# A change to a kernel

A Trainium2 kernel in raw Bass. Each change is traced through the code before it is run; then its result is given, and at the end why.

## The inputs

From the reference program:

~~~python
D_MODEL = 1024
BATCH = 1
SEQ = 512
DEPTH = 2
CHUNK = 64
MIX_WIDTH = D_MODEL
ATT_HEADS = 8
ATT_HEAD_DIM = 64
ATT_WIDTH = ATT_HEADS * ATT_HEAD_DIM
LEFT_CHUNKS = 8
BAND = (LEFT_CHUNKS + 1) * CHUNK
REL_CLIP = 256
RET_HEADS = 4
RET_HEAD_DIM = 128
RET_WIDTH = RET_HEADS * RET_HEAD_DIM
SPLIT_WIDTHS = (ATT_WIDTH, ATT_WIDTH, ATT_WIDTH, ATT_WIDTH,
                RET_WIDTH, RET_WIDTH, RET_WIDTH, RET_WIDTH)
IN_WIDTH = sum(SPLIT_WIDTHS)
EPS = 1e-6
ROPE_BASE = 10000.0
NEG_INF = -1e30
DEPTH_2 = 1
D_MIX = D_MODEL
N_MIXERS = 4
GROUP_W = D_MIX // N_MIXERS
HEAD_DIM = 64
N_HEADS_GROUP = GROUP_W // HEAD_DIM
QK_SCALE = HEAD_DIM ** -0.5
POOL_WINDOWS = (2, 4, 8, 16)
POOL_CH = GROUP_W // len(POOL_WINDOWS)
MAX_WINDOW = 16
RWKV_DECAY_LORA = 64
RWKV_A_LORA = 64
RWKV_GATE_LORA = 128
RWKV_COLS = 3 * GROUP_W + RWKV_DECAY_LORA + RWKV_A_LORA + RWKV_GATE_LORA
RWKV_GN_EPS = 64e-5
GLA_GATE_LORA = 16
GLA_GATE_TAU = 16.0
GLA_COLS = 4 * GROUP_W + GLA_GATE_LORA
def setup_inputs(seed=0):
    out = dict(first_inputs(seed))
    for name, value in second_inputs(seed + 1).items():
        if name != "x":
            out[name + "_2"] = value
    return out
def setup_inputs(seed=0):
    import zlib
    import numpy as np
    out = dict(_drawn_inputs(seed))
    spreads = {}
    factors = {'rel_bias': 6.771,
     'pool_b_2': 8.0,
     'rwkv_w2_2': 2.879,
     'rwkv_k_k_2': 15.825,
     'rwkv_ln_w_2': 2.683,
     'rwkv_ln_b_2': 29.314}
    for name, (base, spread) in spreads.items():
        noise = np.random.default_rng([zlib.crc32(name.encode()), seed]).standard_normal(out[name].shape)
        drawn = base * np.exp(spread * noise) if base else spread * noise
        out[name] = __import__('jax').numpy.asarray(drawn.astype(out[name].dtype))
    for name, factor in factors.items():
        out[name] = (out[name] * factor).astype(out[name].dtype)
    return out
~~~

## The kernel

This version passes the check below. Parts that the changes do not touch are left out, as marked.

~~~python
import math
from contextlib import ExitStack
import concourse.bass as bass
import numpy as np
from concourse import mybir
F32 = mybir.dt.float32
F32R = mybir.dt.float32r
I32 = mybir.dt.int32
ALU = mybir.AluOpType
ACT = mybir.ActivationFunctionType
AX_X = mybir.AxisListType.X
P = 128
SEQ = 512
D = 1024
KT = D // P
TT = SEQ // P
# ... lines 17 to 20 left out
EPS = 1e-6
GN_EPS = 64e-5
# ... lines 23 to 25 left out
G = 256
UNIT = 1024
RAW = 4
SPLIT = 3
# ... lines 30 to 32 left out
ROUND = 12582912.0
COLS = {}
# ... lines 35 to 42 left out
MIXER = {"same_head": (0, 128), "before": (128, 128), "upto": (256, 128), "pairs": (384, 7 * 128),
         "pairs_ts": (384 + 896, 128), "restart": (1408, 512), "inv_count": (1920, 1024)}
N_MIXER = 1920
class Queue:
# ... lines 47 to 49 left out
    def wait(self, *tokens):
        for token in tokens:
            if token is None:
                continue
            sem, value = token
            if value > self.waited.get(sem, 0):
                self.waited[sem] = value
                self.steps.append(lambda eng, s=sem, v=value: eng.wait_ge(s, v))
    def do(self, emit, *tokens):
        self.wait(*tokens)
        if self.chained:
            self.wait(self.now())
        self.count += 1
        self.steps.append(lambda eng: emit(eng).then_inc(self.sem, 1))
        return (self.sem, self.count)
    def quiet(self, emit, *tokens):
        self.wait(*tokens)
        self.steps.append(emit)
    def dma(self, emit, sem, value, *tokens):
        self.wait(*tokens)
        self.steps.append(lambda eng: emit(eng).then_inc(sem, 16))
        return (sem, value)
    def now(self):
        return (self.sem, self.count) if self.count else None
# ... lines 74 to 76 left out
def unit_order(t):
    order = []
    for n in range(2):
        order += [t["w_qk"][n, f] for f in range(8)]
        order += [t["w_tok"][n, g, u] for g in range(6) for u in range(4)]
        order += [t["w_out"][n, f] for f in range(KT)]
    def feed_forward(which):
        units = [t["w_ffn_in"][which, f] for f in range(2 * FT)]
        return units + [t["w_ffn_out"][which, f][:, a:min(a + UNIT, D_FF)]
                        for f in range(KT) for a in range(0, D_FF, UNIT)]
    def mixer_tiles(*tiles):
        return [t["w_mix_f"][f] for f in tiles]
    def mixer_group(g):
        return [t["w_mix_tok"][g, u] for u in range(4)]
    order += feed_forward(0)
    order += mixer_tiles(0, 1)
    order += mixer_tiles(10, 12, 11, 13) + mixer_group(0)
# ... lines 94 to 100 stand in the diff
        def sbuf(name, shape, dt=F32):
            return ctx.enter_context(nc.sbuf_tensor(f"sb_{name}", shape, dt))
        def sem(name):
            return ctx.enter_context(nc.semaphore(name))
        pe, dve, act, pool, sp = (Queue(sem(f"done_{n}"), n in ("dve", "act", "pool")) for n in ("pe", "dve", "act", "pool", "sp"))
        class Region:
            def __init__(self, at, end):
                self.at, self.end = -(-at // 32) * 32, end
            def room(self, name, *shape, dt=F32):
                names[name] = names.get(name, 0) + 1
                size = -(-int(np.prod(shape)) * 4 // 32) * 32
                assert self.at + size <= self.end, (name, self.at + size, self.end)
                h = nc.alloc_sbuf_tensor_at(f"sb_{name}_{names[name]}", [P, *shape], dt, offset=self.at)
                self.at += size
                return h[(slice(None),) * (1 + len(shape))]
        names = {}
        stay = Region(nc.sbuf_base, nc.sbuf_usable_end // 32 * 32)
        x = stay.room("x", KT, SEQ)
        raw = stay.room("raw", RAW, UNIT)
        w_high = stay.room("w_high", SPLIT, UNIT, dt=F32R)
        w_low = stay.room("w_low", SPLIT, UNIT, dt=F32R)
        cols = stay.room("cols", N_COLS)
        shared = stay.room("shared", N_SHARED)
        ones = stay.room("ones", P)
        square = stay.room("square", 2, SEQ)
        inv_rms = stay.room("inv_rms", SEQ)
# ... lines 127 to 134 stand in the diff
        banks = [ctx.enter_context(nc.psum_tensor(f"bank{i}", [P, 512], F32)) for i in range(BANKS)]
        def col(name, i, rows=slice(0, P)):
            at = COLS[name][0] + i
            return cols[rows, at:at + 1]
        ident = shared[:, 0:128]
        bank_free = [[] for _ in range(BANKS)]
        turn = [0]
        held = set()
        def take():
            while True:
                i = turn[0] % BANKS
                turn[0] += 1
                if i not in held:
                    return i
        def psum_group(i, out, pairs, *tokens):
            pe.wait(*bank_free[i])
            pe.wait(*tokens)
            for n, (lhsT, rhs) in enumerate(pairs):
                first, last = n == 0, n == len(pairs) - 1
                emit = (lambda e, o=out, l=lhsT, r=rhs, f=first, z=last:
                        e.matmul(o, l, r, start=f, stop=z))
                if last:
                    return pe.do(emit)
                pe.quiet(emit)
        def transposes(i, blocks, *tokens):
            pe.wait(*bank_free[i])
            pe.wait(*tokens)
            for n, (out, in_) in enumerate(blocks):
                emit = lambda e, o=out, a=in_: e.transpose(o, a, ident)
                if n == len(blocks) - 1:
                    return pe.do(emit)
                pe.quiet(emit)
# ... lines 167 to 169 left out
        order = unit_order(t)
        loaded, parts, used = [], [], [0]
        def load_unit():
            n = len(loaded)
            dram, slot = order[n], n % RAW
            dst = raw[:, slot, 0:dram.shape[-1]]
            loaded.append((dst, sp.dma(lambda e: e.dma_start(dst, dram), raw_sem[slot],
                                       16 * (n // RAW + 1), raw_free[slot])))
        def split_unit():
            n = len(parts)
            src, token = loaded[n]
            width, slot = src.shape[-1], n % SPLIT
            high, low = w_high[:, slot, 0:width], w_low[:, slot, 0:width]
            rounded = copy_act(high, src, token, split_free[slot])
# ... lines 184 to 187 left out
        def next_unit():
            n = used[0]
            used[0] += 1
            while len(parts) < min(n + SPLIT, len(order)):
                split_unit()
            return n % SPLIT, parts[n]
        def three_passes(out, w, v, first, last):
            for n, (a, b) in enumerate(((w[0], v[0]), (w[0], v[1]), (w[1], v[0]))):
                yield (lambda e, a=a, b=b, f=(first and n == 0), z=(last and n == 2):
                       e.matmul(out, a, b, start=f, stop=z))
        def run_products(slot, emits):
            for emit in emits[:-1]:
                pe.quiet(emit)
            split_free[slot] = pe.do(emits[-1])
            return split_free[slot]
        def feature_major(n_units, k_tiles, rhs, *tokens):
            i, k = take(), 0
            pe.wait(*bank_free[i])
            pe.wait(*tokens)
            for _ in range(n_units):
                slot, (high, low, ready) = next_unit()
                pe.wait(ready)
                emits = []
# ... lines 211 to 217 left out
        def token_major(*tokens):
            out = [take() for _ in range(TT)]
            held.update(out)
            for i in out:
                pe.wait(*bank_free[i])
            pe.wait(*tokens)
            for u in range(KT // 2):
                slot, (high, low, ready) = next_unit()
                pe.wait(ready)
                emits = []
# ... lines 228 to 245 left out
        def fence():
            ends = [q.now() for q in (pe, dve, act, pool)]
            for q in (dve, act, pool):
                q.wait(*ends)
# ... lines 250 to 252 left out
        def copy_act(out, in_, *tokens, func=ACT.Identity, scale=1.0, bias=0.0, accum=None):
            return act.do(lambda e: e.activation(out, in_, func, bias=bias, scale=scale,
                                                 accum_out=accum), *tokens)
        def tt(q, out, a, b, op, *tokens):
            return q.do(lambda e: e.tensor_tensor(out, a, b, op), *tokens)
        def ts(q, out, a, s1, s2, op0, op1, *tokens):
            return q.do(lambda e: e.tensor_scalar(out, a, s1, s2, op0, op1), *tokens)
        def stt(out, a, s, b, op0, op1, *tokens):
            return dve.do(lambda e: e.scalar_tensor_tensor(out=out, in0=a, scalar=s, in1=b, op0=op0,
                                                           op1=op1), *tokens)
        def recip(out, in_, *tokens):
            return dve.do(lambda e: e.reciprocal(out, in_), *tokens)
        def split_from_bank(high, low, i, *tokens):
            src = banks[i][:, :]
            if len(high.shape) == 3:
                src = src.rearrange("p (f c) -> p f c", c=P)
            rounded = copy_act(high, src, *tokens)
# ... lines 270 to 273 left out
        for i in range(2):
            src, half = t["xT"][:, 4 * i:4 * i + 4, :], x[:, 4 * i:4 * i + 4, :]
            act.dma(lambda e, s=src, h=half: e.dma_start(h, s), x_sem[i], 16)
        x_loaded = [(x_sem[i], 16) for i in range(2)]
        fixed = [(cols, t["cols"]), (shared, t["shared"]), (positions, t["positions"])]
        for out, src in fixed:
            pool.dma(lambda e, o=out, s=src: e.dma_start(o, s), fixed_sem, 0)
        fixed_done = (fixed_sem, 16 * len(fixed))
        ones_set = dve.do(lambda e: e.memset(ones[:, :], 1.0))
        for _ in range(RAW):
            load_unit()
        for q in (pe, dve, act, pool):
            q.wait(fixed_done)
        pe.wait(ones_set)
        square_free = [None, None]
        norm_bank = [None]
        def start_norm():
            norm_bank[0] = take()
            held.add(norm_bank[0])
        def square_in(f, *tokens):
            return copy_act(square[:, f % 2, :], x[:, f, :], *tokens, *square_free,
                            func=ACT.Square)
        def add_square(f, squared):
            b = norm_bank[0]
            if f == 0:
                pe.wait(*bank_free[b])
            pe.wait(squared)
            for tile in range(TT):
                emit = (lambda e, tile=tile: e.matmul(
                    banks[b][:, tile:tile + 1], square[:, f % 2, tile * P:(tile + 1) * P],
                    ones[:, 0:1], start=(f == 0 and tile == 0), stop=(f == KT - 1),
                    skip_group_check=True))
                if tile == TT - 1:
                    square_free[f % 2] = pe.do(emit)
                else:
                    pe.quiet(emit)
        def finish_norm():
            b = norm_bank[0]
            root = copy_act(inv_rms_t, banks[b][:, 0:TT], square_free[(KT - 1) % 2], dve.now(),
# ... lines 313 to 315 left out
            side = recip(inv_rms_t, inv_rms_t, root)
# ... lines 317 to 324 left out
        def gained(f, gain, *tokens):
            high = copy_act(xg_high[:, f, :], x[:, f, :], *tokens, scale=col(gain, f))
            return stt(xg_low[:, f, :], x[:, f, :], col(gain, f), xg_high[:, f, :].bitcast(F32), ALU.mult,
                       ALU.subtract, high)
        def first_norm(gain):
            start_norm()
            xg_done = None
# ... lines 332 to 340 left out
        def output_product(n_units, rhs, k_tiles, factor, next_gain, *tokens):
            pending = None
            start_norm()
            xg_done = None
            for f in range(KT):
                i, done = feature_major(n_units, k_tiles, rhs, *tokens)
                if pending:
                    add_square(*pending)
                added = stt(x[:, f, :], banks[i][:, :], factor, x[:, f, :], ALU.mult, ALU.add, done)
                bank_free[i] = [added]
                pending = (f, square_in(f, added))
                if next_gain:
                    xg_done = gained(f, next_gain, added, pe_used_xg[0])
            add_square(*pending)
            return xg_done
        pe_used_xg = [None]
        pos_f = small[:, 0:TT]
        TWO_PI = 2 * math.pi
# ... lines 359 to 361 left out
        ready = dve.do(lambda e: e.tensor_copy(pos_f, positions[:, :]))
        first = phase()
# ... lines 364 to 367 left out
        made = ts(dve, turns, angle, 1.0 / TWO_PI, ROUND, ALU.mult, ALU.add, made)
        made = ts(dve, turns, turns, ROUND, None, ALU.subtract, ALU.bypass, made)
        for part in (part1, part2, part3):
            made = stt(angle, turns, -part, angle, ALU.mult, ALU.add, made)
        made = ts(dve, angle, angle, math.pi * (1 - 1e-7), -math.pi * (1 - 1e-7), ALU.min, ALU.max, made)
# ... lines 373 to 564 left out
        rms_done, _ = finish_norm()
        made = {}
# ... lines 567 to 600 left out
        def over_tiles(ap, n=TT):
            return ap.unsqueeze(1).to_broadcast([P, n, ap.shape[-1]])
        def mixers(xg_ready):
# ... lines 604 to 615 left out
            for out, src in loads:
                pool.dma(lambda e, o=out, s=src: e.dma_start(o, s), mixer_sem, 0)
            mixer_in = (mixer_sem, 16 * len(loads))
            for q in (pe, dve, act, pool):
                q.wait(mixer_in)
            def table(name):
                at, n = MIXER[name]
                return mixer[:, at:at + n]
# ... lines 624 to 657 left out
            def to_token(y, f, y_tile, *tokens):
                i = take()
                done = transposes(i, [(banks[i][:, tile * P:(tile + 1) * P],
                                       y[:, tile, f * P:(f + 1) * P]) for tile in range(TT)], *tokens)
                return split_from_bank(y_high[:, y_tile, :], y_low[:, y_tile, :], i, done)
# ... lines 663 to 666 left out
            def halves(ap, m, right, dims="p (n c) -> p n c"):
                v = ap.rearrange(dims, c=2 * m) if "t" not in dims else ap.rearrange(dims, t=TT, c=2 * m)
                at = slice(m, 2 * m) if right else slice(0, m)
                return v[:, :, at] if len(v.shape) == 3 else v[:, :, :, at]
            def pairs(m):
                n = LEVELS.index(m)
                return table("pairs")[:, n * P:(n + 1) * P]
# ... lines 674 to 688 left out
            def linear_attention(name, y, fill):
# ... lines 690 to 758 left out
                for half in range(2):
                    i = take()
                    for tile in (2 * half, 2 * half + 1):
                        for h in range(4):
# ... lines 763 to 768 left out
                            if tile >= 2:
                                for key in range(2):
                                    at = 256 + key * 256 + (tile - 2) * P
                                    products.append((far[:, h, at:at + P], v2[:, key, v_cols]))
                            at = (tile % 2) * G + h * 64
                            done = psum_group(i, banks[i][:, at:at + 64], products, *scores_done,
                                              v_done[name])
                    o_done = copy_act(y[:, 2 * half:2 * half + 2, :],
                                      banks[i][:, :].rearrange("p (a b) -> p a b", b=G), done)
                    bank_free[i] = [o_done]
                squares = E2[0].rearrange("p a b -> p (a b)").rearrange("p (a b) -> p a b", b=G)
                tt(dve, squares, y, y, ALU.mult, o_done, e_free[0])
                width = G if name == "hgrn" else 64
# ... lines 782 to 785 left out
                root = copy_act(ms, ms, reduced, func=ACT.Sqrt, scale=1.0 / width, bias=EPS)
                recip(ms, ms, root)
                tt(dve, split(y), split(y), ms.unsqueeze(2).to_broadcast([P, n_norms, width]), ALU.mult)
                tt(dve, y, y, over_tiles(rows[:, 0 if name == "hgrn" else 3, :]), ALU.mult)
# ... lines 790 to 809 left out
            q2, k2, c2, _ = operands["hgrn"]
            low = E2[0]
# ... lines 812 to 829 left out
            def gla_steps():
                q2, k2, c2, _ = operands["gla"]
# ... lines 832 to 843 left out
                for f in range(2):
# ... lines 845 to 847 left out
                    low = ts(dve, c2[:, f, :], banks[i][:, :], col("gla_b", f), 0.0, ALU.add, ALU.min, done)
# ... lines 849 to 855 left out
            values_h, others = value_steps("hgrn", ACT.Sigmoid), gla_steps()
# ... lines 857 to 877 left out
            values_g, projections = value_steps("gla", ACT.Silu), rwkv_steps()
# ... lines 879 to 891 left out
            kkE, rE, bI, kI = (free_xg.room(n, 2, SEQ) for n in ("kkE", "rE", "bI", "kI"))
            tokA = free_xg.room("tokA", TT, 512)
            tokB = free_xg.room("tokB", TT, 512)
            kept_bytes = 2 * 4 * 2 * SEQ
            last = Region(stay.end - kept_bytes, stay.end)
            g_tok = last.room("g_tok", TT, G)
            eB = last.room("eB", 2, SEQ)
# ... lines 899 to 912 left out
            for half in range(2):
# ... lines 914 to 918 left out
                g_done = copy_act(g_tok[:, 2 * half:2 * half + 2, :],
# ... lines 920 to 924 left out
            before = tt(dve, tmp, cum, sigma, ALU.subtract)
# ... lines 926 to 931 left out
            for f in range(2):
                i = take()
                done = psum_group(i, banks[i][:, :], [(same_head, kI[:, f, :])], sq)
                floored = ts(dve, kI[:, f, :], banks[i][:, :], 1e-24, None, ALU.max, ALU.bypass, done)
                bank_free[i] = [floored]
            root = copy_act(kI, kI, floored, func=ACT.Sqrt)
            recip(kI, kI, root)
            tt(dve, kk, kk, kI, ALU.mult)
            tt(dve, kkE, kk, tmp, ALU.mult, exps)
            tt(dve, bI, kk, a_gate, ALU.mult)
            tt(dve, bI, bI, eI, ALU.mult)
            for f in range(2):
                ts(dve, tmp[:, f, :], a_gate[:, f, :], 1.0, col("rwkv_k_a", f), ALU.subtract, ALU.mult)
                stt(rk[:, f, :], tmp[:, f, :], 1.0, rk[:, f, :], ALU.add, ALU.mult)
                stt(sigma[:, f, :], rr[:, f, :], col("rwkv_r_k", f), rk[:, f, :], ALU.mult, ALU.mult)
            tt(dve, kI, rk, eI, ALU.mult)
            scaled = tt(dve, rE, rr, eB, ALU.mult)
            for tile in range(TT):
                c = slice(tile * P, (tile + 1) * P)
                for out, (a, b) in ((tokA, (kkE, kI)), (tokB, (bI, rv))):
                    i = take()
                    done = transposes(i, [(banks[i][:, n * P:(n + 1) * P], s[:, n % 2, c])
                                          for n, s in enumerate((a, a, b, b))], scaled)
                    tok_done = copy_act(out[:, tile, :], banks[i][:, :], done)
                    bank_free[i] = [tok_done]
            bonus = small[:, 112:128]
            i = take()
            for tile in range(TT):
                for f in range(2):
                    at = 4 * tile + 2 * f
                    done = psum_group(i, banks[i][:, at:at + 2],
                                      [(sigma[:, f, tile * P:(tile + 1) * P], same_head[:, 0:P:64])], scaled)
            bonus_done = copy_act(bonus, banks[i][:, 0:16], done)
# ... lines 965 to 1063 stand in the diff
                                      [(W2T[:, tile, f, 64 * (c % 2):64 * (c % 2) + 64], S[:, f, :])],
                                      s_done, w2_done)
                u_done = stt(U[r, tile, :], banks[i][r, 0:G], -1.0, W1[r, tile, :], ALU.mult, ALU.add, done,
                             w1_done)
                bank_free[i] = [u_done]
                if c % 2 == 0:
                    o_bank = take()
# ... lines 1071 to 1079 stand in the diff
                        lo, hi = slice(f * P, (f + 1) * P), slice(G + f * P, G + (f + 1) * P)
                        done = psum_group(i, banks[i][:, lo],
# ... lines 1082 to 1092 stand in the diff
                                 v=tokB[:, tile, v_cols]:
                                 e.matmul(o, l, v, start=False, stop=False, skip_group_check=True))
                        done = pe.do(lambda e, o=banks[o_bank][:, o_cols], l=M_rb[:, h, m_cols],
                                     v=U[:, tile, o_cols]:
                                     e.matmul(o, l, v, start=False, stop=True, skip_group_check=True))
# ... lines 1098 to 1134 stand in the diff
        rms_done, _ = finish_norm()
        out_sem = sem("out_stored")
        sent = [0]
        def send(f, token):
            sent[0] += 1
            sp.dma(lambda e: e.dma_start(t["outT"][:, f, :], x[:, f, :]), out_sem, 0, token)
        apply_norm("norm_final", send, rms_done)
        sp.wait((out_sem, 16 * sent[0]))
        block = ctx.enter_context(nc.Block())
# ... lines 1144 to 1148 left out
def constants():
    f32 = np.float32
    shared = np.zeros((P, N_SHARED), f32)
    shared[:, 0:128] = np.eye(P)
    lin = np.linspace(0.0, 1.0, RET_DIM // 2, dtype=f32)
    shared[:, 128:192] = (f32(1.0) / np.power(f32(10000.0), lin)).astype(f32)
    j, i = np.arange(P)[:, None], np.arange(SEQ)[None, :]
    decays = np.zeros((P, RET_HEADS, SEQ), f32)
    for h in range(RET_HEADS):
        log_g = np.log1p(-(2.0 ** (-5.0 - h)))
        decays[:, h] = np.where(i // CHUNK >= j // CHUNK, RET_DIM ** -0.5 * np.exp(np.abs(i - j) * log_g), 0)
    r, c = np.arange(P)[:, None], np.arange(P)[None, :]
    mixer = np.zeros((P, N_MIXER + 1024), f32)
    def put(name, a):
        at, n = MIXER[name]
        mixer[:, at:at + n] = a.reshape(a.shape[0], n)
# ... lines 1165 to 1167 left out
    pair = lambda m, s, t: ((s // (2 * m) == t // (2 * m)) & (s // m % 2 == 0) & (t // m % 2 == 1))
    put("pairs", np.stack([pair(m, r, c) for m in LEVELS], 1).astype(f32))
    put("pairs_ts", pair(1, c, r).astype(f32))
    tokens = np.arange(SEQ)
# ... lines 1172 to 1176 left out
def layouts(inputs):
    a = {k: np.asarray(v) for k, v in inputs.items()}
    def tiles(w, m=P):
        k, n = w.shape
        return w.reshape(k // P, P, n // m, m).transpose(2, 1, 0, 3).reshape(n // m, P, -1)
    def groups(w):
        k, n = w.shape
        return w.reshape(k // 256, 2, P, n // 512, 512).transpose(3, 0, 2, 1, 4).reshape(
            n // 512, k // 256, P, 1024)
    out = {"xT": a["x"][0].T.reshape(KT, P, SEQ).transpose(1, 0, 2),
           "positions": a["positions"].astype(np.int32).reshape(TT, P).T}
    w_in = a["w_in"]
    out["w_qk"] = np.stack([tiles(w[:, 0:1024]) for w in w_in])
    order = (4, 5, 2, 3, 6, 7)
    out["w_tok"] = np.stack([np.concatenate([groups(w[:, 512 * g:512 * g + 512]) for g in order])
                             for w in w_in])
    out["w_out"] = np.stack([tiles(w) for w in a["w_out"]])
    r = a["rel_bias"]
    distance = np.arange(P)[:, None] + (SEQ - P) - np.arange(SEQ)[None, :]
    strips = r[:, :, np.clip(distance, -CLIP, CLIP) + CLIP]
    out["strips"] = strips.reshape(2, 2, 4, P, SEQ).transpose(0, 1, 3, 2, 4)
    ffn = [(a["ffn1_w_in_2"][0], a["ffn1_w_out_2"][0]), (a["ffn2_w_in_2"][0], a["ffn2_w_out_2"][0])]
    out["w_ffn_in"] = np.stack([np.stack([tiles(w[:, :D_FF]), tiles(w[:, D_FF:])], 1)
                                .reshape(2 * FT, P, UNIT) for w, _ in ffn])
    out["w_ffn_out"] = np.stack([tiles(w) for _, w in ffn])
    named = {"gain0": a["norm_gain"][0], "gain1": a["norm_gain"][1], "final_gain": a["final_gain"],
             "norm_ffn1": a["norm_ffn1_2"], "norm_mix": a["norm_mix_2"], "norm_ffn2": a["norm_ffn2_2"],
             "norm_final": a["norm_final_2"], "pool_b": a["pool_b_2"], "pool_scale": a["pool_scale_2"],
             "rwkv_mu": a["rwkv_mu_2"], "rwkv_w0": a["rwkv_w0_2"], "rwkv_a0": a["rwkv_a0_2"],
             "rwkv_k_k": a["rwkv_k_k_2"], "rwkv_k_a": a["rwkv_k_a_2"], "rwkv_r_k": a["rwkv_r_k_2"],
             "gla_b": a["gla_b_2"], "lb_logits": a["hgrn_lb_logits_2"]}
    out["cols"] = np.concatenate([named[k].reshape(n, P).T for k, (_, n) in COLS.items()], axis=1)
    out["shared"], out["decays"], out["mixer"] = constants()
    w = a["w_in_2"][0]
    feature_cols = ((0, 256), (1280, 2304), (256, 512), (512, 768), (2304, 2560), (2560, 2816))
# ... lines 1212 to 1218 stand in the diff
    out["gla_w2"] = a["gla_w2_2"][0]
    out["pool_w"] = a["pool_w_2"][0].reshape(2, P, 64).transpose(1, 0, 2)
    out["inv_count"] = out["mixer"][:, N_MIXER:].reshape(P, 2, SEQ)
    out["mixer"] = out["mixer"][:, :N_MIXER]
    return {k: np.ascontiguousarray(v) for k, v in out.items()}
def kernel(**inputs):
    import concourse.bacc as bacc
    from concourse.bass_utils import run_bass_kernel_spmd
    nc = bacc.Bacc("TRN2", target_bir_lowering=False, num_devices=1)
# ... lines 1228 to 1230 left out
    t["outT"] = nc.dram_tensor("outT", (P, KT, SEQ), F32, kind="ExternalOutput").ap()
    build(nc, t)
    got = run_bass_kernel_spmd(nc, [arrays], core_ids=[0]).results[0]["outT"]
    return got.transpose(2, 1, 0).reshape(1, SEQ, D)
~~~

## The check

Each version is built for the chip and then run in the instruction-level simulator with its race detector on. The run must end, and the outputs must be finite and agree with the reference within bounds. A version can fail by a data race, a semaphore race, a deadlock, NaN or inf, wrong values, a read of memory that it has not written, or a refusal by the build. The simulator fills memory that was never written with NaN and refuses most reads of bytes that still belong to an earlier tile. The race detector takes semaphore waits and drains, with what follows from them, as order. Queue order serves between TensorE's matmuls and transposes, except in the row-tile case below; on another engine it does not order a compute instruction's write after an earlier compute instruction's read, whatever the distance. It also counts as data races, when nothing orders them, two engines on one PSUM bank and 32-partition quadrant, reads included; two matmuls from different row tiles of one tiling mode into one bank and quadrant; and two Pool instructions in which different Q7 cores both read or both write the same 16 partitions, the cores being counted from each operand's start partition. A wait on an engine's compute instruction covers its earlier compute instructions. Most reads of SBUF or PSUM bytes last written under another tensor's name are refused, padding included.

## Change 1, to the kernel above

~~~diff
--- before.py
+++ after.py
@@ -94,7 +94,7 @@
     order += mixer_tiles(14, 16, 15, 17) + [t["w_mix_ga"]]
     values, projections = mixer_group(1), mixer_tiles(*range(2, 10))
     order += values[0:2] + projections[0:1] + values[2:4] + projections[1:]
-    order += [t["w_mix_out"][f] for f in range(KT)]
+    order += [t["w_mix_out"][f] for f in range(KT)] + [t["w_mix_out_rwkv"][u] for u in range(2)]
     return order + feed_forward(1)
 def build(nc, t):
     with ExitStack() as ctx:
@@ -127,8 +127,9 @@
         inv_rms_t = stay.room("inv_rms_t", TT)
         small = stay.room("small", 256)
         positions = stay.room("positions", TT, dt=I32)
+        rotary_at = stay.at
         cos2, sin2 = stay.room("cos2", TT, P), stay.room("sin2", TT, P)
-        xg_at = stay.at
+        xg_at = stay.at // 32 * 32
         xg = Region(xg_at, stay.end)
         xg_high, xg_low = xg.room("xg_high", KT, SEQ, dt=F32R), xg.room("xg_low", KT, SEQ, dt=F32R)
         phase_at = xg.at
@@ -965,99 +966,198 @@
             bank_free[i] = [bonus_done]
             fence()
             region = Region(first_at, stay.end - kept_bytes)
-            M_rk, M_rb, XT = (region.room(n, 4, TT * P) for n in ("M_rk", "M_rb", "XT"))
-            AT, X, Pm, CT, A_ak = (region.room(n, 2, TT * P) for n in ("AT", "X", "Pm", "CT", "A_ak"))
-            Gv = region.room("Gv", 2, TT * 64)
-            W1 = region.room("W1", TT, G)
+            M_rk, M_rb = (region.room(n, 4, TT * P) for n in ("M_rk", "M_rb"))
             W2T = region.room("W2T", TT, 2, P)
-            def gram(h, left, right):
+            y_at = region.at
+            XT, AT, X = (region.room(n, 4, TT * P) for n in ("XT", "AT", "X"))
+            Gv = region.room("Gv", 4, TT * 64)
+            A_ak, CT = (region.room(n, 2, TT * P) for n in ("A_ak", "CT"))
+            Pm = region.room("Pm", 4, TT * P)
+            W1 = Region(rotary_at, xg_at).room("W1", TT, G)
+            def gram(h, left, right, *tokens):
                 r, f = slice(64 * (h % 2), 64 * (h % 2) + 64), h // 2
                 i = take()
                 for tile in range(TT):
                     c = slice(tile * P, (tile + 1) * P)
                     done = psum_group(i, banks[i][:, c], [(left[r, f, c], right[r, f, c])], scaled)
                 return i, done
-            def masked(out, h, left, right, mask):
+            def masked(out, h, left, right, mask, *tokens):
                 i, done = gram(h, left, right)
-                made = tt(dve, tiles4(out), tiles4(banks[i][:, :]), over_tiles(mask), ALU.mult, done)
+                made = tt(dve, tiles4(out), tiles4(banks[i][:, :]), over_tiles(mask), ALU.mult, done,
+                          *tokens)
                 bank_free[i] = [made]
                 return made
-            def per_tile(left, right, *tokens, width=P, out=lambda b, tile: b[:, tile * P:(tile + 1) * P]):
+            def per_tile(left, right, *tokens, out=lambda b, tile: b[:, tile * P:(tile + 1) * P]):
                 i = take()
                 for tile in range(TT):
                     done = psum_group(i, out(banks[i], tile), [(left(tile), right(tile))], *tokens)
                 return i, done
             def tile_of(ap):
                 return lambda tile: ap[:, tile * P:(tile + 1) * P]
-            for pair in (0, 2):
-                made = {}
-                for s in range(2):
-                    h = pair + s
-                    masked(X[:, s, :], h, kkE, bI, table("pairs_ts"))
-                    stt(tiles4(X[:, s, :]), tiles4(X[:, s, :]), -1.0, over_tiles(ident), ALU.mult, ALU.add)
-                    masked(AT[:, s, :], h, bI, kkE, table("before"))
-                    tt(dve, tiles4(XT[:, h, :]), tiles4(AT[:, s, :]), over_tiles(pairs(1)), ALU.mult)
-                    made[s] = stt(tiles4(XT[:, h, :]), tiles4(XT[:, h, :]), -1.0, over_tiles(ident),
-                                  ALU.mult, ALU.add)
-                    masked(A_ak[:, s, :], h, kI, kkE, table("before"))
-                    masked(M_rk[:, h, :], h, kI, rE, table("upto"))
-                    m_done = masked(M_rb[:, h, :], h, bI, rE, table("upto"))
-                for m in (2, 4, 8, 16, 32):
-                    for s in range(2):
-                        h = pair + s
-                        below = tt(pool, tiles4(CT[:, s, :]), tiles4(AT[:, s, :]), over_tiles(pairs(m)),
-                                   ALU.mult, made[s], pe.now())
-                        i, done = per_tile(tile_of(CT[:, s, :]), tile_of(X[:, s, :]), below, made[s])
-                        p_done = copy_act(Pm[:, s, :], banks[i][:, :], done)
-                        bank_free[i] = [p_done]
-                        half_of = lambda ap, right, m=m: lambda tile: halves(tile_of(ap)(tile), m, right)
-                        compact = lambda b, tile, m=m: b[:, tile * 64:(tile + 1) * 64].rearrange(
-                            "p (n c) -> p n c", c=m)
-                        def update(ap, right, i, done, m=m):
-                            part = halves(ap, m, right)
-                            bank_free[i] = [tt(dve, part, part, banks[i][:, 0:256].rearrange(
-                                "p (n c) -> p n c", c=m), ALU.subtract, done)]
-                            return bank_free[i][0]
-                        if m < 32:
-                            i, done = per_tile(tile_of(XT[:, h, :]), half_of(Pm[:, s, :], False), p_done,
-                                               out=compact)
-                            update(X[:, s, :], False, i, done)
-                        i, done = per_tile(tile_of(Pm[:, s, :]), half_of(XT[:, h, :], True), p_done,
-                                           out=compact)
-                        made[s] = update(XT[:, h, :], True, i, done)
-                for s in range(2):
-                    h = pair + s
+            cols64 = lambda b, tile: b[:, tile * 64:(tile + 1) * 64]
+            HEADS = range(4)
+            x_done, xt_done, ct_free = {}, {}, [None, None]
+            below = {}
+            def next_below(m, h):
+                below[h] = tt(pool, tiles4(CT[:, h % 2, :]), tiles4(AT[:, h, :]), over_tiles(pairs(m)),
+                              ALU.mult, xt_done[h], ct_free[h % 2])
+            for h in HEADS:
+                at_done = masked(AT[:, h, :], h, bI, kkE, table("before"))
+                tt(dve, tiles4(XT[:, h, :]), tiles4(AT[:, h, :]), over_tiles(pairs(1)), ALU.mult, at_done)
+                xt_done[h] = stt(tiles4(XT[:, h, :]), tiles4(XT[:, h, :]), -1.0, over_tiles(ident),
+                                 ALU.mult, ALU.add)
+                if h < 2:
+                    next_below(2, h)
+                masked(X[:, h, :], h, kkE, bI, table("pairs_ts"))
+                x_done[h] = stt(tiles4(X[:, h, :]), tiles4(X[:, h, :]), -1.0, over_tiles(ident), ALU.mult,
+                                ALU.add)
+            def side_products():
+                used, g_made = [None, None], None
+                for h in HEADS:
+                    made = masked(A_ak[:, h % 2, :], h, kI, kkE, table("before"), used[h % 2])
+                    yield
                     v_cols = slice(G + h * 64, G + (h + 1) * 64)
-                    cols64 = lambda b, tile: b[:, tile * 64:(tile + 1) * 64]
-                    i, done = per_tile(tile_of(A_ak[:, s, :]), lambda tile: tokB[:, tile, v_cols], m_done,
-                                       tok_done, out=cols64)
-                    g_made = copy_act(Gv[:, s, :], banks[i][:, 0:TT * 64], done)
-                    bank_free[i] = [g_made]
-                    i, done = per_tile(tile_of(XT[:, h, :]),
-                                       lambda tile: Gv[:, s, tile * 64:(tile + 1) * 64], g_made, made[s],
-                                       out=cols64)
-                    w1_done = copy_act(W1[:, :, h * 64:(h + 1) * 64],
-                                       banks[i][:, 0:TT * 64].rearrange("p (a b) -> p a b", b=64), done,
-                                       scale=-1.0)
-                    bank_free[i] = [w1_done]
-                    r = slice(64 * s, 64 * s + 64)
-                    i, done = per_tile(lambda tile: tokA[:, tile, h * 64:(h + 1) * 64], tile_of(XT[:, h, :]),
-                                       out=lambda b, tile: b[r, tile * P:(tile + 1) * P])
-                    w2_done = copy_act(W2T[r, :, h // 2, :], tiles4(banks[i][r, :]), done)
-                    bank_free[i] = [w2_done]
+                    i, used[h % 2] = per_tile(tile_of(A_ak[:, h % 2, :]), lambda tile: tokB[:, tile, v_cols],
+                                              made, tok_done, out=cols64)
+                    gv_done[h] = copy_act(Gv[:, h, :], banks[i][:, 0:TT * 64], used[h % 2])
+                    bank_free[i] = [gv_done[h]]
+                    m_done.append(masked(M_rk[:, h, :], h, kI, rE, table("upto")))
+                    yield
+                    m_done.append(masked(M_rb[:, h, :], h, bI, rE, table("upto")))
+                    yield
+            gv_done, m_done = {}, []
+            side = side_products()
+            for m in (2, 4, 8, 16, 32):
+                p_done = {}
+                half_of = lambda ap, right, m=m: lambda tile: halves(tile_of(ap)(tile), m, right)
+                compact = lambda b, tile, m=m: b[:, tile * 64:(tile + 1) * 64].rearrange(
+                    "p (n c) -> p n c", c=m)
+                def update(ap, right, i, done, m=m):
+                    part = halves(ap, m, right)
+                    bank_free[i] = [tt(dve, part, part, banks[i][:, 0:256].rearrange(
+                        "p (n c) -> p n c", c=m), ALU.subtract, done)]
+                    return bank_free[i][0]
+                def product(h):
+                    i, done = per_tile(tile_of(CT[:, h % 2, :]), tile_of(X[:, h, :]), below[h], x_done[h])
+                    ct_free[h % 2] = done
+                    p_done[h] = copy_act(Pm[:, h, :], banks[i][:, :], done)
+                    bank_free[i] = [p_done[h]]
+                    if h < 2:
+                        next_below(m, h + 2)
+                    elif m < 32:
+                        next_below(2 * m, h - 2)
+                def updates(h):
+                    if m < 32:
+                        i, done = per_tile(tile_of(XT[:, h, :]), half_of(Pm[:, h, :], False), p_done[h],
+                                           xt_done[h], out=compact)
+                        x_done[h] = update(X[:, h, :], False, i, done)
+                    i, done = per_tile(tile_of(Pm[:, h, :]), half_of(XT[:, h, :], True), p_done[h],
+                                       xt_done[h], out=compact)
+                    xt_done[h] = update(XT[:, h, :], True, i, done)
+                product(0)
+                product(1)
+                for h in HEADS:
+                    if h + 2 < 4:
+                        updates(h)
+                        product(h + 2)
+                    else:
+                        next(side, None)
+                        updates(h)
+                next(side, None)
+            for _ in side:
+                pass
+            w_done = []
+            for h in HEADS:
+                i, done = per_tile(tile_of(XT[:, h, :]), lambda tile: Gv[:, h, tile * 64:(tile + 1) * 64],
+                                   gv_done[h], xt_done[h], out=cols64)
+                w1_done = copy_act(W1[:, :, h * 64:(h + 1) * 64],
+                                   banks[i][:, 0:TT * 64].rearrange("p (a b) -> p a b", b=64), done,
+                                   scale=-1.0)
+                bank_free[i] = [w1_done]
+                r = slice(64 * (h % 2), 64 * (h % 2) + 64)
+                i, done = per_tile(lambda tile: tokA[:, tile, h * 64:(h + 1) * 64], tile_of(XT[:, h, :]),
+                                   out=lambda b, tile: b[r, tile * P:(tile + 1) * P])
+                w2_done = ts(dve, W2T[r, :, h // 2, :], tiles4(banks[i][r, :]), 1.0, None, ALU.mult,
+                             ALU.bypass, done)
+                bank_free[i] = [w2_done]
             fence()
+            region = Region(y_at, stay.end - kept_bytes)
+            y_high, y_low = (region.room(part, KT, SEQ, dt=F32R) for part in ("y_high", "y_low"))
+            offset = region.room("offset", TT, G)
+            for f in range(2):
+                for name, y_tile in (("hgrn", 2), ("gla", 4)):
+                    to_token(y_tok[name], f, y_tile + f)
+                rounded = copy_act(y_high[:, f, :], y_pool[:, f, :])
+                y_done = tt(dve, y_low[:, f, :], y_pool[:, f, :], y_high[:, f, :].bitcast(F32),
+                            ALU.subtract, rounded)
+            for tile in range(TT):
+                heads = lambda ap: ap.rearrange("p (h d) -> p h d", d=64)
+                tt(pool, heads(offset[:, tile, :]), heads(tokB[:, tile, G:]),
+                   bonus[:, 4 * tile:4 * tile + 4].unsqueeze(2).to_broadcast([P, 4, 64]), ALU.mult, bonus_done)
+            tt(pool, offset, offset, over_tiles(rows[:, 2, :]), ALU.add)
+            tt(pool, offset, offset, g_tok, ALU.mult, g_done)
+            gate_ready = tt(pool, g_tok, g_tok, over_tiles(rows[:, 1, :]), ALU.mult)
+            def output_parts():
+                for f in range(KT):
+                    i = take()
+                    held.add(i)
+                    pe.wait(*bank_free[i], y_done)
+                    slot, (high, low, ready) = next_unit()
+                    pe.wait(ready)
+                    emits = []
+                    for k in range(6):
+                        c = slice(k * P, (k + 1) * P)
+                        emits += three_passes(banks[i][:, :], (high[:, c], low[:, c]),
+                                              (y_high[:, k, :], y_low[:, k, :]), k == 0, k == 5)
+                    for emit in emits[:9]:
+                        pe.quiet(emit)
+                    yield
+                    done = run_products(slot, emits[9:])
+                    bank_free[i] = [tt(dve, x[:, f, :], x[:, f, :], banks[i][:, :], ALU.add, done)]
+                    held.discard(i)
+                    yield
+            filler = output_parts()
             U = kkE.rearrange("p a b -> p (a b)").rearrange("p (a b) -> p a b", b=G)
             out_r = y_tok["rwkv"]
             free_k = kI.rearrange("p a b -> p (a b)")
-            S, S1, fade = (free_k[:, n * 256:(n + 1) * 256].rearrange("p (a b) -> p a b", b=P)
-                           for n in range(3))
+            S, S1, *fades = (free_k[:, n * 256:(n + 1) * 256].rearrange("p (a b) -> p a b", b=P)
+                             for n in range(4))
             s_done = dve.do(lambda e: e.memset(S, 0.0))
+            fade_free = [None, None]
             n_chunks = SEQ // CHUNK
             o_bank = None
+            def finish_tile(tile, o_done):
+                out, squares = out_r[:, tile, :], U[:, tile, :]
+                mean, var = small[:, 128 + 8 * tile:132 + 8 * tile], small[:, 132 + 8 * tile:136 + 8 * tile]
+                per_head = lambda ap: ap.unsqueeze(2).to_broadcast([P, 4, 64])
+                dve.do(lambda e: e.tensor_reduce(mean, heads(out), AX_X, ALU.add), o_done)
+                ts(dve, mean, mean, 1.0 / 64, None, ALU.mult, ALU.bypass)
+                tt(dve, heads(out), heads(out), per_head(mean), ALU.subtract)
+                tt(dve, squares, out, out, ALU.mult)
+                summed = dve.do(lambda e: e.tensor_reduce(var, heads(squares), AX_X, ALU.add))
+                root = copy_act(var, var, summed, func=ACT.Sqrt, scale=1.0 / 64, bias=GN_EPS)
+                yield
+                recip(var, var, root)
+                tt(dve, heads(out), heads(out), per_head(var), ALU.mult)
+                tt(dve, out, out, g_tok[:, tile, :], ALU.mult, gate_ready)
+                gated = tt(dve, out, out, offset[:, tile, :], ALU.add)
+                yield
+                i = take()
+                done = transposes(i, [(banks[i][:, f * P:(f + 1) * P], out[:, f * P:(f + 1) * P])
+                                      for f in range(2)], gated)
+                part = (slice(None), slice(6, 8), slice(tile * P, (tile + 1) * P))
+                src = banks[i][:, 0:G].rearrange("p (f c) -> p f c", c=P)
+                rounded = copy_act(y_high[part], src, done)
+                bank_free[i] = [tt(dve, y_low[part], src, y_high[part].bitcast(F32), ALU.subtract, rounded)]
+                y_rwkv.append(bank_free[i][0])
+                yield
+            y_rwkv, finishing = [], iter(())
             for c in range(n_chunks):
                 tile, r = c // 2, slice(64 * (c % 2), 64 * (c % 2) + 64)
+                fade = fades[c % 2]
                 for f in range(2):
-                    faded = copy_act(fade[:, f, :], same_head, s_done, scale=eB[:, f, 64 * c + 63:64 * c + 64])
+                    faded = copy_act(fade[:, f, :], same_head, fade_free[c % 2],
+                                     scale=eB[:, f, 64 * c + 63:64 * c + 64])
                 i = take()
                 for f in range(2):
                     done = psum_group(i, banks[i][r, f * P:(f + 1) * P],
@@ -1071,9 +1171,14 @@
                     held.add(o_bank)
                     pe.wait(*bank_free[o_bank])
                 for f in range(2):
-                    pe.quiet(lambda e, o=banks[o_bank][r, f * P:(f + 1) * P],
-                             l=rE[:, f, 64 * c:64 * c + 64], s=S[:, f, :], first=(f == 0):
-                             e.matmul(o, l, s, start=first, stop=False, skip_group_check=True))
+                    emit = (lambda e, o=banks[o_bank][r, f * P:(f + 1) * P],
+                            l=rE[:, f, 64 * c:64 * c + 64], s=S[:, f, :], first=(f == 0):
+                            e.matmul(o, l, s, start=first, stop=False, skip_group_check=True))
+                    if f == 0:
+                        pe.quiet(emit)
+                    else:
+                        s_read = pe.do(emit)
+                next(filler, None)
                 if c < n_chunks - 1:
                     i = take()
                     for f in range(2):
@@ -1082,11 +1187,13 @@
                                           [(tokA[r, tile, hi], tokB[r, tile, hi]),
                                            (tokB[r, tile, lo], U[r, tile, lo])], u_done)
                     tt(dve, S1, banks[i][:, 0:G].rearrange("p (a b) -> p a b", b=P), S, ALU.add, done)
-                    s_done = tt(dve, S, S1, fade, ALU.mult, faded)
+                    s_done = tt(dve, S, S1, fade, ALU.mult, faded, s_read)
+                    fade_free[c % 2] = s_done
                     bank_free[i] = [s_done]
+                next(finishing, None)
                 if c % 2 == 1:
-                    pe.wait(u_done)
-                    for h in range(4):
+                    pe.wait(u_done, *m_done)
+                    for h in HEADS:
                         v_cols, o_cols = slice(G + h * 64, G + (h + 1) * 64), slice(h * 64, (h + 1) * 64)
                         m_cols = slice(tile * P, (tile + 1) * P)
                         pe.quiet(lambda e, o=banks[o_bank][:, o_cols], l=M_rk[:, h, m_cols],
@@ -1098,37 +1205,36 @@
                     o_done = copy_act(out_r[:, tile, :], banks[o_bank][:, 0:G], done)
                     bank_free[o_bank] = [o_done]
                     held.discard(o_bank)
-            heads = lambda ap: ap.rearrange("p t (h d) -> p (t h) d", d=64)
-            per_head = lambda ap: ap.unsqueeze(2).to_broadcast([P, 16, 64])
-            mean, var = small[:, 128:144], small[:, 144:160]
-            o16, u16 = heads(out_r), heads(U)
-            dve.do(lambda e: e.tensor_reduce(mean, o16, AX_X, ALU.add), o_done)
-            ts(dve, mean, mean, 1.0 / 64, None, ALU.mult, ALU.bypass)
-            tt(dve, o16, o16, per_head(mean), ALU.subtract)
-            tt(dve, u16, o16, o16, ALU.mult)
-            summed = dve.do(lambda e: e.tensor_reduce(var, u16, AX_X, ALU.add))
-            root = copy_act(var, var, summed, func=ACT.Sqrt, scale=1.0 / 64, bias=GN_EPS)
-            recip(var, var, root)
-            tt(dve, o16, o16, per_head(var), ALU.mult)
-            tt(dve, out_r, out_r, over_tiles(rows[:, 1, :]), ALU.mult)
-            tt(dve, out_r, out_r, over_tiles(rows[:, 2, :]), ALU.add)
-            for tile in range(TT):
-                tt(dve, U[:, tile, :].rearrange("p (h d) -> p h d", d=64),
-                   tokB[:, tile, G:].rearrange("p (h d) -> p h d", d=64),
-                   bonus[:, 4 * tile:4 * tile + 4].unsqueeze(2).to_broadcast([P, 4, 64]), ALU.mult, bonus_done)
-            tt(dve, out_r, out_r, U, ALU.add)
-            y_r = tt(dve, out_r, out_r, g_tok, ALU.mult, g_done)
-            fence()
-            region = Region(first_at, stay.end)
-            y_high, y_low = (region.room(part, KT, SEQ, dt=F32R) for part in ("y_high", "y_low"))
-            for f in range(2):
-                rounded = copy_act(y_high[:, f, :], y_pool[:, f, :])
-                tt(dve, y_low[:, f, :], y_pool[:, f, :], y_high[:, f, :].bitcast(F32), ALU.subtract, rounded)
-            for name, y_tile in (("hgrn", 2), ("rwkv", 4), ("gla", 6)):
-                for f in range(2):
-                    y_done = to_token(y_tok[name], f, y_tile + f, y_r)
-            return output_product(1, lambda k: (y_high[:, k, :], y_low[:, k, :]), KT, 1.0, "norm_ffn2",
-                                  y_done)
+                    for _ in finishing:
+                        pass
+                    finishing = finish_tile(tile, o_done)
+                next(filler, None)
+            for _ in filler:
+                pass
+            for _ in finishing:
+                pass
+            pending = None
+            start_norm()
+            for f in range(KT):
+                if f % 4 == 0:
+                    slot, (high, low, ready) = next_unit()
+                    pe.wait(ready)
+                i = take()
+                pe.wait(*bank_free[i], *y_rwkv)
+                emits = []
+                for k in range(2):
+                    at = (2 * (f % 4) + k) * P
+                    emits += three_passes(banks[i][:, :], (high[:, at:at + P], low[:, at:at + P]),
+                                          (y_high[:, 6 + k, :], y_low[:, 6 + k, :]), k == 0, k == 1)
+                done = run_products(slot, emits)
+                if pending:
+                    add_square(*pending)
+                added = tt(dve, x[:, f, :], x[:, f, :], banks[i][:, :], ALU.add, done)
+                bank_free[i] = [added]
+                pending = (f, square_in(f, added))
+                xg_done = gained(f, "norm_ffn2", pe_used_xg[0])
+            add_square(*pending)
+            return xg_done
         xg_ready = feed_forward(0, xg_ready, "norm_mix")
         xg_ready = mixers(xg_ready)
         feed_forward(1, xg_ready, None)
@@ -1212,7 +1318,10 @@
     out["w_mix_f"] = np.concatenate([tiles(w[:, lo:hi]) for lo, hi in feature_cols])
     out["w_mix_ga"] = tiles(np.pad(w[:, 3328:], ((0, 0), (0, P - 16))))[0]
     out["w_mix_tok"] = np.concatenate([groups(w[:, 768:1280]), groups(w[:, 2816:3328])])
-    out["w_mix_out"] = tiles(a["w_out_2"][0])
+    w = a["w_out_2"][0]
+    out["w_mix_out"] = tiles(np.concatenate([w[0:512], w[768:1024]]))
+    out["w_mix_out_rwkv"] = tiles(w[512:768], 512).reshape(2, P, 2, 4, P).transpose(
+        0, 1, 3, 2, 4).reshape(2, P, UNIT)
     out["rows"] = np.stack([np.broadcast_to(a[k][0], (P, G)) for k in
                             ("hgrn_norm_2", "rwkv_ln_w_2", "rwkv_ln_b_2", "gla_norm_2")], axis=1)
     out["lora"] = np.stack([np.concatenate([a["rwkv_w2_2"][0], a["rwkv_a2_2"][0]]), a["rwkv_g2_2"][0]], 1)
~~~

### Trace

1. The diff, hunk by hunk.
 - `unit_order`: two `w_mix_out_rwkv` units after the eight `w_mix_out` units.
 - `rotary_at` marks the start of `cos2`/`sin2`; `xg_at` is rounded down to 32.
 - Triangular inverse: four heads at once, `CT` and `A_ak` in two slots, `W1` on the rotary bytes, `W2T` evacuated by DVE, `side_products` interleaved.
 - After the fence: `y_high`, `y_low`, `offset` at `y_at`; Pool prepares `offset` and `g_tok`; a filler accumulates output products in a held bank.
 - Chunk loop: two fades, `s_read`, a per-tile `finish_tile`.
 - The tail becomes a two-tile rwkv product, with no fence before it.
 - Host layouts of `w_out` are split.

2. Units and layouts. `w[0:512]` and `w[768:1024]` give `tiles` shape (8, 128, 768), k order pool, hgrn, gla; `y_high` tiles 0-1, 2-3, 4-5 match. The rwkv array is [u, p, k, f, c], transposed to [u, p, f, k, c]; the read `at = (2 * (f % 4) + k) * P` agrees, at most 7·128+128 = 1024. Eight `next_unit` calls in the filler, then two at f=0 and f=4, consume exactly the order.

3. Could `next_unit` split into a slot still being read? Unit n splits up to n+2, whose slot held n-1. `run_products` for n-1 sets `split_free` before the filler reaches its next `next_unit`. In the tail the f=3 product sets it before f=4 calls. Closed.

4. Space. The inverse region was 55296 bytes: 24576 + 20480 + 2048 + 4096 + 4096. Now M 16384, W2T 4096, XT/AT/X 24576, Gv 4096, A_ak/CT 8192, Pm 8192 = 65536. The start `first_at` is set in left-out lines, so no total can be formed. `W1` needs 4·256·4 = 4096, exactly the two 2048-byte rotary tables. The y region needs 36864 of the 45056 bytes after `y_at`, so it stays below `kept_bytes`.

5. Is `CT` overwritten while PE reads it? m=2: `next_below(2,0)` and `(2,1)` fill slots 0 and 1. `product(0)` sets `ct_free[0]`, then `next_below(2,2)` waits on it; `product(2)` does the same for `(4,0)`. At m=32 `product(2)` and `product(3)` start none. Each `below[h]` is set before its product, and `AT` is never changed after `xt_done`.

6. Are X, XT and Pm ordered? `product(h)` waits `below[h]` and `x_done[h]`; the Pm copy waits its PE token, which covers the previous level's PE reads of Pm. `updates` issues the X product, then the XT product; each DVE update waits the token of its own product, and the XT product reads XT before its update is issued. At m=32 only XT changes, as before. `m` and `h` are consumed within the call, so no late binding occurs.

7. Side generator: 12 yields, 15 calls with a default. `A_ak[h % 2]` is rewritten only after `used[h % 2]`. `used` is local there and does not disturb the unit counter. All eight M tokens are waited by `pe.wait(u_done, *m_done)`.

8. W loop. `tokA` has no token of its own, but PE waited `tok_done` in the side products and `xt_done[h]` in the preceding W1 product. The DVE `tensor_scalar` from PSUM to `W2T` has one PSUM input and equal start partitions. `w1_done` (ACT) and `w2_done` (DVE) are last tokens and cover earlier heads.

9. The y region overlays XT, AT, X, Gv, A_ak, CT. The fence makes DVE, ACT and Pool wait on every engine, PE's reads included. `to_token` waits only bank tokens, yet PE has waited on far later DVE and Pool tokens, covering `y_tok`. `y_done` is the last DVE op, after the last ACT write; it covers tiles 0-5 of both halves.

10. Pool: `offset` = bonus·v, + ln_b, ·g; then g_tok·ln_w. With `out * g_tok + offset` this equals the removed expression. Operands are all SBUF from partition 0, and Pool waits on itself. DVE waits `gate_ready`, the last Pool op, before either read.

11. Filler bank: 6·3 = 18 matmuls, 9 quiet, yield, 9 more. The bank is in `held`, so no other group starts there; the Trainium skill's PSUM page says `first_mm` clears bits in the one bank it addresses, so interleaved groups elsewhere leave this sum alone. 16 `next` calls match 16 yields.

12. Chunk loop. `free_k` is 1024 columns: S, S1 and two fades fill it exactly; kI's last PE readers precede the fence. c=0 and 1 write fades 0 and 1 with no token; c=2 waits `s_done` of c=0; c=7 waits c=5's and is unread. The S write waits `s_read` and the delta product, so both PE reads are done.

13. `finish_tile` overwrites `U[:, tile, :]` with squares. Are PE reads of U finished? The reduce waits `o_done`, ACT after the last M_rb matmul; the S update was issued earlier on PE, and the Trainium skill's TensorE page states that matmuls start and complete in program order. `mean`/`var` occupy columns 128 to 159 of `small`, past bonus at 112-127. Tile 0: step one at c=2, step two at c=3, then drained; tile 3 drains after the loop.

14. Bank use there: ACT reads the transposes, DVE waits `rounded`, then frees the bank. No two engines meet on it.

15. The removed fence: `gained` writes `xg_high` over the `free_xg` tensors. Could PE or Pool still read them? `square_in(f, added)` makes ACT wait `added`, a DVE op after PE's product, hence after all earlier PE reads; DVE had already waited `gate_ready`, covering Pool's `tokB` reads. `xg_low` waits `high`. Closed without the fence.

16. Weighing. No printed access is unordered and the algebra agrees. The riskiest new access is the `gained` write over U, rE, S and `tokB` without a fence; `pending = (f, square_in(f, added))` just before it closes it. The residual doubt is 10240 more bytes over an unseen `first_at`. The forecast is a pass.

Verdict before the run: it passes the check (chance of passing: 86 in 100).

### Result

The version passed the check.

## Why change 1 passed

A near version failed with a data race:

~~~text
PsumBankConflict: PSUM bank conflict (core 0): DVE READ(bank7) and the earlier PE WRITE(bank7) both use PSUM bank 7, partitions 64-95, and nothing orders them: the earlier instruction is PE instruction #5703 and engine DVE is only synchronized with PE instructions through #5693.
Prior Instruction I-6620 :  PE Matmult out=[dt.float32@bank7_set+64:[[512, 128], [1, 64]]] in=[dt.float32@sb_Gv_1_154_set+576:[[1024, 128], [1, 64]], dt.float32@sb_XT_1_151_set+1152:[[2048, 128], [1, 128]]] start_tensor_calc=True stop_tensor_calc=True tile_size=(128, 128) tile_position=(0, 0)  update:S[done_pe]++1
[cut]
~~~

From that version to this one:

~~~diff
--- before.py
+++ after.py
@@ -1078,5 +1078,6 @@
                 i, done = per_tile(lambda tile: tokA[:, tile, h * 64:(h + 1) * 64], tile_of(XT[:, h, :]),
                                    out=lambda b, tile: b[r, tile * P:(tile + 1) * P])
-                w2_done = dve.do(lambda e: e.tensor_copy(W2T[r, :, h // 2, :], tiles4(banks[i][r, :])), done)
+                w2_done = ts(dve, W2T[r, :, h // 2, :], tiles4(banks[i][r, :]), 1.0, None, ALU.mult,
+                             ALU.bypass, done)
                 bank_free[i] = [w2_done]
             fence()
~~~

The place most easily broken is the W2T evacuation. Every `Queue` step is a stored function run after the whole kernel has been traced, so a bare lambda sees the last values of the variables it names. The near version's `dve.do(lambda e: e.tensor_copy(W2T[r, :, h // 2, :], tiles4(banks[i][r, :])), done)` names `r`, `h` and `i`, which `mixers` reassigns later. After the chunk loop `r` is 64 to 127, `h` is 3, and `i` is the last bank taken in the tail. Its token `done` was fixed at trace time.

The message fits: a DVE read of bank 7 from partition 64, ordered with PE only through #5693, against #5703. By its offsets #5703 is head 2's W1 product for tile 1 (Gv 576 = 512 + 64). With eight PE instructions per head, #5693 ends head 0's W2 product. The reader is therefore likely head 0's copy, waiting for its own product but reading the stale-bound bank.

In the passing version `ts(dve, W2T[r, :, h // 2, :], tiles4(banks[i][r, :]), ...)` evaluates both operands at the call and keeps them as parameters. Read, write and token then belong to one head. The deciding rule, late binding in a deferred lambda, comes from the code; the bank-conflict rule is in the message.

On a chip. No chip run of this version is shown, and a pass in the simulator leaves that open.

The trace in hindsight. The forecast rested on steps 5 to 15, whose closures hold on recount. The gap is step 8: it checked the W2T evacuation for a single PSUM input, partitions and tokens, but not when its operands are bound. Step 6 raised binding, "so no late binding occurs", only for the level updates. Step 4's space doubt rested on the left-out `first_at` and is settled by the pass. Step 15 rested partly on the left-out definition of `free_xg`; the pass shows no conflict from the removed fence under the checker. The 65536, 36864 and 45056 byte sums, the 12 yields against 15 calls, and the 16 against 16 all recount.

To carry over. When a change moves an instruction into a loop of deferred emits, check whether each lambda names loop variables directly or receives operands through a helper's parameters or defaults, because its wait token is fixed at trace time either way.
